# # Output-projection tail and merge stage: residual and layernorm transfers moved to the sync queue, residual and merge operand transfers ordered behind the weight loads

A Trainium2 kernel in Tile, reviewed for correctness before it was run.

## The reference

~~~python
import math
import jax, jax.numpy as jnp
from jax import lax
import numpy as np
D_MODEL = 2048
BATCH = 1
SEQ = 512
DEPTH = 1
DEC_BATCH = 8
DEC_SEQ = 4
PAST_LEN = 4096
PAGE_SIZE = 128
M_HEADS = 4
M_WIDTH = D_MODEL
M_HEAD_DIM = M_WIDTH // M_HEADS
M_CHUNK = 64
A_HEADS = 32
A_HEAD_DIM = 64
A_KV_HEADS = 4
A_GROUP = A_HEADS // A_KV_HEADS
A_WIDTH = A_HEADS * A_HEAD_DIM
A_KV_WIDTH = A_KV_HEADS * A_HEAD_DIM
WINDOW = 128
DN_ALPHA = (2.0 * DEPTH) ** 0.25
DN_BETA = (8.0 * DEPTH) ** -0.25
LN_EPS = 1e-5
SPLITS = (M_WIDTH, M_WIDTH, M_WIDTH, M_WIDTH, M_WIDTH,
          A_WIDTH, A_KV_WIDTH, A_KV_WIDTH, A_WIDTH,
          D_MODEL, D_MODEL,
          M_HEADS, M_HEADS)
SPLIT_SCALES = (1.0, 1.0, DN_BETA, 1.0, 1.0,
                1.0, 1.0, DN_BETA, 1.0,
                1.0, 1.0,
                1.0, 1.0)
IN_COLS = sum(SPLITS)
kernel_name = 'hybrid_mlstm_swa_decode_step'
def _layernorm(x, w, b):
    xf = x.astype(jnp.float32)
    mu = jnp.mean(xf, axis=-1, keepdims=True)
    var = jnp.mean(jnp.square(xf - mu), axis=-1, keepdims=True)
    return (xf - mu) * lax.rsqrt(var + LN_EPS) * w.astype(jnp.float32) + b.astype(jnp.float32)
def _alibi_slopes():
    return 2.0 ** (-8.0 * jnp.arange(1, A_HEADS + 1, dtype=jnp.float32) / A_HEADS)
def _in_proj(x, w_in, b_igate, b_fgate):
    B, T, _ = x.shape
    u = jnp.einsum('btd,dc->btc', x, w_in)
    parts = []
    start = 0
    for width in SPLITS:
        parts.append(u[..., start:start + width])
        start += width
    q_m, k_m, v_m, o_m, z_m, q_a, k_a, v_a, z_a, g_m, g_a, i_pre, f_pre = parts
    mh = lambda a: a.reshape(B, T, M_HEADS, M_HEAD_DIM)
    ig = (i_pre + b_igate).astype(jnp.float32)
    lf = jax.nn.log_sigmoid((f_pre + b_fgate).astype(jnp.float32))
    return (mh(q_m), mh(k_m), mh(v_m), o_m, z_m,
            q_a.reshape(B, T, A_KV_HEADS, A_GROUP, A_HEAD_DIM),
            k_a.reshape(B, T, A_KV_HEADS, A_HEAD_DIM),
            v_a.reshape(B, T, A_KV_HEADS, A_HEAD_DIM),
            z_a, g_m, g_a, ig, lf)
def _mlstm_chunk(carry, inp):
    C, n, m = carry
    q, k, v, ig, lf = inp
    L = q.shape[2]
    b = jnp.cumsum(lf, axis=-1)
    causal = jnp.tril(jnp.ones((L, L), dtype=bool))
    log_d = jnp.where(causal, b[..., :, None] - b[..., None, :] + ig[..., None, :], -jnp.inf)
    log_inter = b + m[..., None]
    m_row = jnp.maximum(jnp.max(log_d, axis=-1), log_inter)
    d = jnp.exp(log_d - m_row[..., None])
    inter = jnp.exp(log_inter - m_row)
    s = jnp.einsum('bhtd,bhsd->bhts', q, k) * d
    num = jnp.einsum('bhts,bhsd->bhtd', s, v) + inter[..., None] * jnp.einsum('bhtk,bhkv->bhtv', q, C)
    den = jnp.sum(s, axis=-1) + inter * jnp.einsum('bhtk,bhk->bht', q, n)
    h = num / jnp.maximum(jnp.abs(den), jnp.exp(-m_row))[..., None]
    b_last = b[..., -1]
    log_w = b_last[..., None] - b + ig
    m_new = jnp.maximum(b_last + m, jnp.max(log_w, axis=-1))
    w = jnp.exp(log_w - m_new[..., None])
    decay = jnp.exp(b_last + m - m_new)
    C_new = decay[..., None, None] * C + jnp.einsum('bhsk,bhsv->bhkv', w[..., None] * k, v)
    n_new = decay[..., None] * n + jnp.einsum('bhs,bhsk->bhk', w, k)
    return (C_new, n_new, m_new), h
def _mlstm(q, k, v, ig, lf, C0, n0, m0):
    B, T = q.shape[:2]
    L = math.gcd(M_CHUNK, T)
    nc = T // L
    def to_chunks(a):
        a = a.astype(jnp.float32).reshape((B, nc, L) + a.shape[2:])
        return jnp.moveaxis(jnp.moveaxis(a, 1, 0), 3, 2)
    qc = to_chunks(q) * (M_HEAD_DIM ** -0.5)
    carry0 = (C0.astype(jnp.float32), n0.astype(jnp.float32), m0.astype(jnp.float32))
    (C, n, m), h = lax.scan(_mlstm_chunk, carry0,
                            (qc, to_chunks(k), to_chunks(v), to_chunks(ig), to_chunks(lf)))
    h = jnp.swapaxes(jnp.moveaxis(h, 0, 1), 2, 3).reshape(B, T, M_HEADS, M_HEAD_DIM)
    return h, C, n, m
def _sink_attend(q, k, v, dist, valid, slopes, sinks):
    s = jnp.einsum('...qhgd,...khd->...hgqk', q, k).astype(jnp.float32) * (A_HEAD_DIM ** -0.5)
    s = s - slopes.reshape(A_KV_HEADS, A_GROUP)[:, :, None, None] * dist[..., None, None, :, :].astype(jnp.float32)
    s = jnp.where(valid[..., None, None, :, :], s, -jnp.inf)
    sink = jnp.broadcast_to(sinks.astype(jnp.float32).reshape(A_KV_HEADS, A_GROUP)[:, :, None, None],
                            s.shape[:-1] + (1,))
    p = jax.nn.softmax(jnp.concatenate([s, sink], axis=-1), axis=-1)[..., :-1]
    return jnp.einsum('...hgqk,...khd->...qhgd', p.astype(v.dtype), v)
def _swa_prompt(q, k, v, slopes, sinks):
    B, S = q.shape[:2]
    nb = S // WINDOW
    qb = q.reshape(B, nb, WINDOW, A_KV_HEADS, A_GROUP, A_HEAD_DIM)
    kb = k.reshape(B, nb, WINDOW, A_KV_HEADS, A_HEAD_DIM)
    vb = v.reshape(B, nb, WINDOW, A_KV_HEADS, A_HEAD_DIM)
    pad = ((0, 0), (1, 0), (0, 0), (0, 0), (0, 0))
    kk = jnp.concatenate([jnp.pad(kb, pad)[:, :-1], kb], axis=2)
    vv = jnp.concatenate([jnp.pad(vb, pad)[:, :-1], vb], axis=2)
    qi = jnp.arange(WINDOW)[:, None]
    kj = jnp.arange(2 * WINDOW)[None, :]
    dist = qi + WINDOW - kj
    blk = jnp.arange(nb)[:, None, None]
    valid = (dist >= 0) & (dist < WINDOW) & ((blk > 0) | (kj >= WINDOW))
    out = _sink_attend(qb, kk, vv, dist, valid, slopes, sinks)
    return out.reshape(B, S, A_WIDTH)
def _swa_sample(q, k_new, v_new, k_buf, v_buf, slopes, sinks):
    B, T = q.shape[:2]
    Wb = k_buf.shape[1]
    k_all = jnp.concatenate([k_buf.astype(k_new.dtype), k_new], axis=1)
    v_all = jnp.concatenate([v_buf.astype(v_new.dtype), v_new], axis=1)
    qi = jnp.arange(T)[:, None]
    kj = jnp.arange(Wb + T)[None, :]
    dist = Wb + qi - kj
    valid = (dist >= 0) & (dist < WINDOW)
    out = _sink_attend(q, k_all, v_all, dist, valid, slopes, sinks)
    return out.reshape(B, T, A_WIDTH), k_all[:, T:], v_all[:, T:]
def _merge(x, h_m, o_m, z_m, h_a, z_a, g_m, g_a, mlstm_norm_w, w_proj_m, w_proj_a, w_out, ln_w, ln_b):
    B, T, _ = x.shape
    mu = jnp.mean(h_m, axis=-1, keepdims=True)
    var = jnp.mean(jnp.square(h_m - mu), axis=-1, keepdims=True)
    hn = (h_m - mu) * lax.rsqrt(var + LN_EPS) * mlstm_norm_w.astype(jnp.float32).reshape(M_HEADS, M_HEAD_DIM)
    br_m = hn.reshape(B, T, M_WIDTH) * jax.nn.sigmoid(o_m) * jax.nn.silu(z_m)
    br_a = h_a * jax.nn.silu(z_a)
    y = (jax.nn.sigmoid(g_m) * jnp.einsum('btc,cd->btd', br_m, w_proj_m)
         + jax.nn.sigmoid(g_a) * jnp.einsum('btc,cd->btd', br_a, w_proj_a))
    out = jnp.einsum('btc,cd->btd', y, w_out)
    return _layernorm(DN_ALPHA * x + out, ln_w, ln_b).astype(x.dtype)
def setup_inputs(seed: int = 0) -> dict:
    key = jax.random.key(seed)
    ks = jax.random.split(key, 18)
    f32 = jnp.float32
    wb = min(WINDOW, PAST_LEN)
    col_scale = jnp.concatenate([jnp.full((w,), s, f32) for w, s in zip(SPLITS, SPLIT_SCALES)])
    return {
        'x_prompt': jax.random.normal(ks[0], (BATCH, SEQ, D_MODEL), f32),
        'x_sample': jax.random.normal(ks[1], (DEC_BATCH, DEC_SEQ, D_MODEL), f32),
        'state_mlstm_C': jax.random.normal(ks[2], (DEC_BATCH, M_HEADS, M_HEAD_DIM, M_HEAD_DIM), f32),
        'state_mlstm_n': jax.random.normal(ks[3], (DEC_BATCH, M_HEADS, M_HEAD_DIM), f32),
        'state_mlstm_m': 0.5 * jax.random.normal(ks[4], (DEC_BATCH, M_HEADS), f32),
        'state_attn_k': jax.random.normal(ks[5], (DEC_BATCH, wb, A_KV_HEADS, A_HEAD_DIM), f32),
        'state_attn_v': 0.6 * jax.random.normal(ks[6], (DEC_BATCH, wb, A_KV_HEADS, A_HEAD_DIM), f32),
        'w_in': jax.random.normal(ks[7], (D_MODEL, IN_COLS), f32) * (D_MODEL ** -0.5) * col_scale,
        'b_igate': 0.1 * jax.random.normal(ks[8], (M_HEADS,), f32),
        'b_fgate': jnp.linspace(3.0, 6.0, M_HEADS, dtype=f32) + 0.1 * jax.random.normal(ks[9], (M_HEADS,), f32),
        'mlstm_norm_w': 1.0 + 0.1 * jax.random.normal(ks[10], (M_WIDTH,), f32),
        'attn_sinks': 0.5 * jax.random.normal(ks[11], (A_HEADS,), f32),
        'w_proj_m': jax.random.normal(ks[12], (M_WIDTH, D_MODEL), f32) * (M_WIDTH ** -0.5) * DN_BETA,
        'w_proj_a': jax.random.normal(ks[13], (A_WIDTH, D_MODEL), f32) * (A_WIDTH ** -0.5) * DN_BETA,
        'w_out': jax.random.normal(ks[14], (D_MODEL, D_MODEL), f32) * (D_MODEL ** -0.5) * DN_BETA,
        'ln_w': 1.0 + 0.1 * jax.random.normal(ks[15], (D_MODEL,), f32),
        'ln_b': 0.1 * jax.random.normal(ks[16], (D_MODEL,), f32),
    }
def reference(x_prompt, x_sample, state_mlstm_C, state_mlstm_n, state_mlstm_m, state_attn_k, state_attn_v,
              w_in, b_igate, b_fgate, mlstm_norm_w, attn_sinks, w_proj_m, w_proj_a, w_out, ln_w, ln_b):
    slopes = _alibi_slopes()
    y_p = x_prompt
    for _ in range(DEPTH):
        (q_m, k_m, v_m, o_m, z_m, q_a, k_a, v_a, z_a, g_m, g_a, ig, lf) = _in_proj(y_p, w_in, b_igate, b_fgate)
        Bp, Sp = y_p.shape[:2]
        C0 = jnp.zeros((Bp, M_HEADS, M_HEAD_DIM, M_HEAD_DIM), jnp.float32)
        n0 = jnp.zeros((Bp, M_HEADS, M_HEAD_DIM), jnp.float32)
        m0 = jnp.zeros((Bp, M_HEADS), jnp.float32)
        h_m, C_p, n_p, m_p = _mlstm(q_m, k_m, v_m, ig, lf, C0, n0, m0)
        h_a = _swa_prompt(q_a, k_a, v_a, slopes, attn_sinks)
        buf = min(WINDOW, Sp)
        k_buf_p = k_a[:, Sp - buf:]
        v_buf_p = v_a[:, Sp - buf:]
        y_p = _merge(y_p, h_m, o_m, z_m, h_a, z_a, g_m, g_a, mlstm_norm_w, w_proj_m, w_proj_a, w_out, ln_w, ln_b)
    y_s = x_sample
    for _ in range(DEPTH):
        (q_m, k_m, v_m, o_m, z_m, q_a, k_a, v_a, z_a, g_m, g_a, ig, lf) = _in_proj(y_s, w_in, b_igate, b_fgate)
        h_m, C_s, n_s, m_s = _mlstm(q_m, k_m, v_m, ig, lf, state_mlstm_C, state_mlstm_n, state_mlstm_m)
        h_a, k_buf_s, v_buf_s = _swa_sample(q_a, k_a, v_a, state_attn_k, state_attn_v, slopes, attn_sinks)
        y_s = _merge(y_s, h_m, o_m, z_m, h_a, z_a, g_m, g_a, mlstm_norm_w, w_proj_m, w_proj_a, w_out, ln_w, ln_b)
    return (y_p, y_s, C_p, n_p, m_p, k_buf_p, v_buf_p, C_s, n_s, m_s, k_buf_s, v_buf_s)
_drawn_inputs = setup_inputs
def setup_inputs(seed=0):
    import zlib
    import numpy as np
    out = dict(_drawn_inputs(seed))
    spreads = {}
    factors = {'mlstm_norm_w': 8.0, 'attn_sinks': 8.0, 'w_proj_a': 3.275}
    for name, (base, spread) in spreads.items():
        noise = np.random.default_rng([zlib.crc32(name.encode()), seed]).standard_normal(out[name].shape)
        drawn = base * np.exp(spread * noise) if base else spread * noise
        out[name] = __import__('jax').numpy.asarray(drawn.astype(out[name].dtype))
    for name, factor in factors.items():
        out[name] = (out[name] * factor).astype(out[name].dtype)
    return out
~~~

## The kernel before

This version passed the check below.

Parts that the change does not touch are left out, as marked.

~~~python
from contextlib import ExitStack
import numpy as np
import concourse.bass as bass
from concourse import mybir
F32 = mybir.dt.float32
F32R = mybir.dt.float32r
AF = mybir.ActivationFunctionType
ALU = mybir.AluOpType
D = 2048
SEQ = 512
NB = 8
NTS = 4
NS = NB * NTS
T = SEQ + NS
KT = D // 128
MH = 4
MD = 512
AH = 32
KVH = 4
GRP = 8
HD = 64
QM, KM, VM, OM, ZM, QA, KA, VA_, ZA, GM, GA, GI = (
    0, 2048, 4096, 6144, 8192, 10240, 12288, 12544, 12800, 14848, 16896, 18944)
ALPHA = float(np.float32(2.0 ** 0.25))
EPS = 1e-5
NEG = -1.0e30
MSCALE = float(np.float32(MD ** -0.5))
SLOPES = [float(np.float32(2.0 ** (-8.0 * (h + 1) / AH))) for h in range(AH)]
# ... lines 29 to 53 left out
def _build(tc, nc, i, o, es):
    PSUM = bass.MemoryType.PSUM
    ALL = slice(0, 128)
    def pool(stack, name, bufs, space=None, side=None):
# ... lines 58 to 61 left out
        return stack.enter_context(tc.tile_pool(name=name, bufs=bufs, **kw))
    y_p, y_s, C_p, n_p, m_p, kb_p, vb_p, C_s, n_s, m_s, kb_s, vb_s = o
    V, A, G, PE = nc.vector, nc.scalar, nc.gpsimd, nc.tensor
# ... lines 65 to 76 left out
    def sm():
        return psB.tile([128, 512], F32, tag="sm", name=nm("sm"))
    def ev(n=T):
        return evp.tile([128, n], F32, tag="ev", name=nm("ev"))
# ... lines 81 to 100 left out
    cc = cst.tile([128, C_Q], F32, name="cc")
    nc.sync.dma_start(cc[:, C_ID:C_ID + 128], i["consts"][:, C_ID:C_ID + 128])
    ident = cc[:, C_ID:C_ID + 128]
    wn = cst.tile([128, 16], F32, name="wn")
    bi = cst.tile([4, 2], F32, name="bi")
    m0t = cst.tile([4, NB], F32, name="m0t")
    m0 = m0t[:]
    sinkb = cst.tile([128, AH], F32, name="sinkb")
    nsinkb = cst.tile([128, AH], F32, name="nsinkb")
    sinkc = cst.tile([128, 1], F32, name="sinkc")
    mh = cst.tile([128, 8], F32, name="mh")
    ones_r = cst.tile([128, 2], F32R, name="ones_r")
    colT1 = cst.tile([128, 5, 4, 4], F32, name="colT1")
    colT2 = cst.tile([128, 5, 3, 4], F32, name="colT2")
    nM = cst.tile([4, T], F32, name="nM")
    dcb = cst.tile([128, MH, NB], F32, name="dcb")
    dcc = cst.tile([8, MH], F32, name="dcc")
    m8r = cst.tile([128, 8], F32R, name="m8r")
    d_brm = dr.tile([16, 128, T], F32, name="d_brm")
    d_bra = dr.tile([16, 128, T], F32, name="d_bra")
    d_qa = dr.tile([16, 128, NS], F32, name="d_qa")
    d_ka = dr.tile([2, 128, T], F32, name="d_ka")
    d_vr = dr.tile([T, 256], F32, name="d_vr")
    d_ks = dr.tile([NS, 256], F32, name="d_ks")
    d_q = dr.tile([16, 128, T], F32, name="d_q")
    d_k = dr.tile([16, 128, T], F32, name="d_k")
    d_v = dr.tile([16, 128, T], F32, name="d_v")
    d_g = dr.tile([16, 128, T], F32, name="d_g")
    d_sgm = dr.tile([16, 128, T], F32, name="d_sgm")
    d_sga = dr.tile([16, 128, T], F32, name="d_sga")
    d_t = dr.tile([16, 128, T], F32, name="d_t")
    d_y = dr.tile([16, 128, T], F32, name="d_y")
    d_o = dr.tile([12, 128, T], F32, name="d_o")
    def kview(name):
        return i[name].rearrange("(kt p) c -> p kt c", p=128)
    win = kview("w_in")
    def load_part(raw, wv, c0, half, ks_=slice(0, 8)):
        state["load"] = nc.sync.dma_start(raw[:, ks_], wv[:, half * 8 + ks_.start:half * 8 + ks_.stop, c0:c0 + 128])
    def load_half(wv, c0, half):
        raw = wr.tile([128, 8, 128], F32, tag="raw", name=nm("raw"))
        load_part(raw, wv, c0, half)
        return raw
    def split(raw, p=None, tags=("wh", "wl"), parts=1):
        p = p or wp
        wh = p.tile([128, 8, 128], F32R, tag=tags[0], name=nm("wh"))
        wl = p.tile([128, 8, 128], F32R, tag=tags[1], name=nm("wl"))
# ... lines 147 to 150 left out
        return wh, wl
    def products(ps, half, wh, wl, xh, xl, cols, every=8):
        for kk in range(8):
            k = half * 8 + kk
# ... lines 155 to 160 left out
    EVEN = ((0, 0, 272), (1, 272, 272))
    def bank():
        return psA.tile([128, 512], F32, tag="bank", name=nm("bank"))
    def mm():
        return [bank(), bank()]
    def gemm(wv, c0, xh, xl, cols=EVEN, raws=(None, None), every=8, prio=0, before=None, parts=(1, 1)):
        ps = mm()
        for half in range(2):
# ... lines 169 to 177 left out
        return ps
    def halves(ps, ap, r=ALL):
        return [(ps[f][r, :HT], ap[:, f * HT:f * HT + HT]) for f in range(2)]
    def hilo(src, hi, lo, eng=None):
        A.copy(hi, src)
        (eng or V).tensor_tensor(out=lo, in0=src, in1=r32(hi), op=ALU.subtract)
    def act_tiles(p, s):
        return [p.tile([128, 4, T], F32R, tag="act", name=nm(s)) for _ in range(4)]
    def whole(tiles):
        return lambda k, c, w: tiles[k // 4][:, k % 4, c:c + w]
    HT = T // 2
    def quad(p, s):
        return [p.tile([128, 8, HT], F32R, tag="act", name=nm(s + n)) for n in "hl"]
    a11, a21 = quad(act, "a11"), quad(act, "a21")
    xk2 = [[act.tile([128, 4, T], F32R, tag="act", name=nm("xk2")) for _ in range(2)] for _ in range(2)]
# ... lines 193 to 201 left out
    S = {}
# ... lines 203 to 209 left out
    n2r = tx.tile([128, 8, HT], F32, name="n2r")[:]
    s1r, n3r = (act2.tile([128, 8, HT], F32, tag="act", name=nm("r"))[:] for _ in range(2))
# ... lines 212 to 219 left out
    for c0, n in ((0, 256), (256, 256), (512, 512), (1024, 512), (1536, 512)):
        if c0 < 1536:
            t_ = xr.tile([128, 4, n], F32, tag=f"x{n}", name=nm("xr"))[:]
        else:
            t_ = act2.tile([128, 8, HT], F32, tag="act", name=nm("xr"))[:].rearrange("p a b -> p (a b)")
# ... lines 225 to 227 left out
        if c0 == 256:
            raw0.append(load_half(win, VA_, 0))
            for c in range(0, D, 1024):
                xs_ = wr2.tile([128, 8, 128], F32, tag="raw2", name=nm("xs"))
# ... lines 232 to 273 left out
    def t5(dt=F32, n=T):
        return t544.tile([128, n], dt, tag="t544", name=nm("t"))
# ... lines 276 to 288 left out
    def gates_half(ps, half):
        raw = wr.tile([128, 8, 128], F32, tag="raw", name=nm("graw"))
        nc.sync.dma_start(raw[:, :, 0:8], win[:, half * 8:half * 8 + 8, GI:GI + 8])
        wa = wp.tile([128, 8, 128], F32R, tag="wh", name=nm("wga"))
        wb = wp.tile([128, 8, 128], F32R, tag="wl", name=nm("wgb"))
# ... lines 294 to 301 left out
        for kk in range(8):
            k = half * 8 + kk
            for n, (a, b) in enumerate(((wa, xh), (wb, xl))):
                for f, c, w in EVEN:
                    PE.matmul(ps[f][:, :w], a[:, kk], b(k, c, w),
                              start=(k == 0 and n == 0), stop=(k == 15 and n == 1))
    def gates(ps):
        def row(n=T):
            return t5(n=n)[:4]
# ... lines 311 to 471 left out
    def ahead_of_sums():
        return tc.high_priority(offset=500)
    def gates_between(half):
        with ahead_of_sums():
            gates_half(gates_ps, half)
# ... lines 477 to 495 left out
    XS = [quarter(a11), quarter(S["s1"]), quarter(S["n2"]), side_by_side(xk2, 0), quarter(S["n3"]), quarter(S["s4"]),
          side_by_side(xk2, HT)]
    BANK = [0, 1, 2, 0, 2, 1, 2]
    def raw2():
        return wr2.tile([128, 8, 128], F32, tag="raw2", name=nm("raw2"))
# ... lines 501 to 533 left out
    def gather(w, n):
        A0, D0, B0 = (w["bank", b][:, :HT] if ("bank", b) in w else None for b in range(3))
        sc = w["scale"]
        if n == 0:
            w["p1"] = pe_.tile([128, HT], F32, tag="p1", name=nm("p1"))
# ... lines 539 to 554 left out
        elif n == 5:
            V.scalar_tensor_tensor(c12, D0, sc, c12, op0=ALU.mult, op1=ALU.add)
        else:
            V.scalar_tensor_tensor(c21, B0, sc, p1, op0=ALU.mult, op1=ALU.subtract)
    AHEAD = 400
    def paired(work):
        steps = [(w, n) for w in work for n in range(7)]
        ready = 0
        with tc.issue_after(state["load"].ins):
            load_a(work[0])
            load_b(work[0])
        for at, (w, n) in enumerate(steps):
            while ready < min(at + 3, len(steps)):
                with tc.high_priority(offset=AHEAD):
                    prepare(*steps[ready])
                ready += 1
            p = at // 7 + 1
            if p < len(work):
                if n == 3:
                    load_a(work[p])
                elif n == 4:
                    load_b(work[p])
            half_product(w, n)
            with tc.high_priority(offset=AHEAD):
                gather(w, n)
            if n == 6:
# ... lines 581 to 587 left out
    def btile(p, shape, tag, dt=F32):
        return bp[p].tile(shape, dt, tag=tag, name=nm(tag))
    def scores_tile():
        return btile("bs", [128, 4, 256], "s")
    def kv_head(kvh):
        kk, r = kvh // 2, (kvh % 2) * 64
        raw = scores_tile()
        kraw = raw[:, 0:2].rearrange("p a b -> p (a b)")
        vraw = blk(raw[:, 2])
        for half in (0, 64):
            nc.sync.dma_start(kraw[half:half + 64], d_ka[kk, r:r + 64, 0:SEQ])
        nc.sync.dma_start(vraw, d_vr[0:SEQ, kvh * 64:kvh * 64 + 64].rearrange("(b p) c -> p b c", p=128))
        k1, k2 = btile("b1", [128, SEQ], "k1", F32R), btile("b1", [128, SEQ], "k2", F32R)
        VA = btile("b1", [128, 4, 128], "VA", F32R)
# ... lines 602 to 604 left out
    def attention(k, qs, sz, kv):
# ... lines 606 to 608 left out
        for a in range(2):
            nb = btile("b1", [128, 256], f"nb{a}")
            A.activation(nb[:], cc[:, C_DIST:C_DIST + 256], AF.Copy, scale=SLOPES[2 * k + a])
            s_ = scores_tile()
            mx, mn, sums = (btile("bm", [128, 4], t_) for t_ in ("mx", "mn", "sums"))
            h = slice(2 * k + a, 2 * k + a + 1)
            for j in range(4):
                if j % 2 == 0:
                    pp = sm()
                w0 = 128 if j == 0 else 0
                c0, k0 = (j % 2) * 256, max(j - 1, 0) * 128
                for n, kx in enumerate((k1, k2)):
                    PE.matmul(pp[:, c0 + w0:c0 + 256], qs[a][:, j * 128:j * 128 + 128], kx[:, k0:k0 + 256 - w0],
                              start=(n == 0), stop=(n == 1))
# ... lines 623 to 627 left out
        for a in range(2):
            s_, mx, mn, sums, h = st[a]
            for j in range(4):
                sj = s_[:, j, 128 if j == 0 else 0:256]
                A.activation(sj, sj, AF.Exp, bias=mn[:, j:j + 1], scale=-1.0, accum_out=sums[:, j:j + 1])
            A.activation(mx[:], mn[:], AF.Exp, bias=sinkb[:, h])
            V.tensor_tensor(out=sums[:], in0=sums[:], in1=mx[:], op=ALU.add)
            V.reciprocal(sums[:], sums[:])
            for j in range(4):
                sj = s_[:, j, 128 if j == 0 else 0:256]
                A.activation(sj, sj, AF.Copy, scale=sums[:, j:j + 1])
            yield
        yield
        for a in range(2):
            s_ = st[a][0]
            ph, pl = (btile("bt", [128, 7, 128], t_, F32R) for t_ in ("ph", "pl"))
            for m0_, m1_ in ((0, 4), (4, 7)):
                pt = sm()
                for m in range(m0_, m1_):
                    b, own = m // 2, m % 2 == 0
                    PE.transpose(pt[:, (m - m0_) * 128:(m - m0_) * 128 + 128],
                                 s_[:, b, 128:256] if own else s_[:, b + 1, 0:128], ident)
                n = m1_ - m0_
                hilo(blk(pt[:, 0:n * 128], n), ph[:, m0_:m1_], pl[:, m0_:m1_])
# ... lines 652 to 654 left out
            for b in range(4):
                n = 256 if b < 3 else 128
                for m, p_ in enumerate((ph, pl)):
                    PE.matmul(po[:, b * 128:b * 128 + n], VA[:, b], p_[:, 2 * b:2 * b + n // 128],
                              start=(b == 0 and m == 0), stop=(b == 3 and m == 1), skip_group_check=True)
# ... lines 660 to 670 left out
    def end_qz(k):
        def end(o1, o2):
            until(lambda: state["open"] and state["done"] == k)
            qs = []
            with tc.high_priority(offset=AHEAD):
                for a in range(2):
                    q = btile("bq", [128, T], "q", F32R)
# ... lines 678 to 688 left out
    def attentions():
        while gates_ in live:
            yield
        esG.close()
        with tc.issue_after(state["gates_end"].ins):
            V.tensor_scalar(nsinkb[:], sinkb[:], -1.0, None, op0=ALU.mult)
        with tc.issue_after(state["load"].ins):
            for src, dst in ((d_ks, kb_s), (d_vr[SEQ:T], vb_s)):
                nc.sync.dma_start(dst[:, 124:128].rearrange("b t k d -> b t (k d)"),
# ... lines 698 to 718 left out
    def sample_attention():
        t1, t2 = pool(esT, "t1", 1), pool(esT, "t2", 1)
        gas = t1.tile([128, 16, NS], F32, name="gas")
        qraw = t1.tile([128, 2, GRP, NS], F32, name="qraw")
        qas = t1.tile([128, 2, NB, GRP, NTS], F32, name="qas")
        kas = t1.tile([128, 2, NS], F32, name="kas")
        vas = t1.tile([32, 256], F32, name="vas")
# ... lines 726 to 728 left out
        for kvh in range(KVH):
            half = slice((kvh % 2) * 64, (kvh % 2) * 64 + 64)
            for a in range(2):
                nc.sync.dma_start(qraw[half, kvh // 2, a::2],
                                  d_qa[kvh * 4:kvh * 4 + 4, a * 64:a * 64 + 64].rearrange("k p t -> p k t"))
        kb = t1.tile([128, NB, 256], F32, name="kb")
        vb = t1.tile([128, NB, 256], F32, name="vb")
        nc.sync.dma_start(kb[:], i["state_attn_k"].rearrange("b t k d -> t b (k d)"))
        nc.sync.dma_start(vb[:], i["state_attn_v"].rearrange("b t k d -> t b (k d)"))
        E = t1.tile([128, NB, 132], F32, name="E")
        En = t1.tile([128, 9 * NS], F32, name="En")
        G.memset(En[:], 0.0)
        st = t1.tile([128, 4, NB], F32, name="sast")
# ... lines 742 to 745 left out
        def keysT(b2_):
            kTs = []
            for bb in range(2):
# ... lines 749 to 751 left out
                kT = t1.tile([128, 2, 128], F32, tag=f"kT{bb}", name=nm("kT"))
# ... lines 753 to 788 left out
        def weightsT(b2_):
            PTs = []
            for bb in range(2):
# ... lines 792 to 794 left out
                PE.transpose(pt[:32, 128:256], En[:, b * NS:b * NS + NS], ident)
                p_, t_ = (t1, "kT") if b2_ % 2 else (t2, "PT")
                PT = p_.tile([128, 2, 128], F32, tag=f"{t_}{bb}", name=nm("PT"))
                A.copy(PT[:, 0], pt[:, 0:128])
# ... lines 799 to 801 left out
        def values_of(b2_, PTs):
# ... lines 803 to 808 left out
            O = t2.tile([128, 2, HD], F32, tag="O", name=nm("O"))
# ... lines 810 to 838 left out
    def layernorm_rows(n, den, em, parts, hn, w):
        s = w.tile([128, 16], F32, tag="lns", name=nm("lns"))[:n]
        st = w.tile([128, 2, 6], F32, tag="lnst", name=nm("lnst"))[:n]
        V.scalar_tensor_tensor(s[:, 0:1], den, -1.0, em, op0=ALU.mult, op1=ALU.max)
        V.tensor_tensor(out=s[:, 0:1], in0=den, in1=s[:, 0:1], op=ALU.max)
        V.reciprocal(s[:, 0:1], s[:, 0:1])
        for n_, part in enumerate(parts):
            V.bn_stats(st[:, n_], part)
        V.bn_aggr(s[:, 2:4], st[:, 0:len(parts)])
# ... lines 848 to 862 left out
    def st1(shape, tag, dt=F32, p="s1p"):
        return sp[p].tile(shape, dt, tag=tag, name=nm(tag))
    def w512():
        return sp["sw"].tile([128, 512], F32, tag="w", name=nm("w"))
    def load_C(h, b):
        ct = sp["sC"].tile([128, 4, 512], F32, tag="C", name=nm("C"))
        nc.sync.dma_start(ct[:], i["state_mlstm_C"][b, h].rearrange("(c p) v -> p c v", p=128))
        return ct
    def sample_prep(h, r):
        qs = st1([128, 4, NS], "qs", p="sw")
        ks_, vs = (st1([128, 4, NS], t_) for t_ in ("ks", "vs"))
        hc = slice(h * 4, h * 4 + 4)
        for t_, d_ in ((qs, d_q), (ks_, d_k), (vs, d_v)):
            nc.sync.dma_start(t_[:], d_[hc, :, SEQ:T].rearrange("c p t -> p c t"))
        nh_ = w512()
        nh = nh_[:8]
# ... lines 879 to 957 left out
    def sample_head(h):
# ... lines 959 to 962 left out
        def store():
            with tc.issue_after(state["load"].ins):
                for dst, src in stores:
                    nc.sync.dma_start(dst, src)
            stores.clear()
        for b in range(NB):
# ... lines 969 to 974 left out
            for j in range(4 + b % 2):
                yield
                if j == 0:
                    store()
                elif j == 2 and b + 1 < NB:
                    with tc.issue_after(state["load"].ins):
                        nxt = load_C(h, b + 1)
            if b == 0:
                pC = sm()
            with tc.high_priority(offset=3000):
                for c in range(4):
                    PE.matmul(pC[c * 32:c * 32 + 32, :], qz[:, c], ct[:, c],
# ... lines 987 to 1003 left out
    def samples():
# ... lines 1005 to 1014 left out
        for k in range(PF):
            st = pf.tile([128, T], F32, tag="pf", name=nm("pf"))
# ... lines 1017 to 1025 left out
    def end_oz(k):
        def end(o, z_):
            sg = st1([128, T], "sz", p="pz")
            A.activation(sg[:], z_[:], AF.Sigmoid)
            A.activation(o[:], o[:], AF.Sigmoid)
            V.scalar_tensor_tensor(sg[:], z_[:], wn[:, k:k + 1], sg[:], op0=ALU.mult, op1=ALU.mult)
            G.tensor_tensor(out=sg[:], in0=sg[:], in1=o[:], op=ALU.mult)
            nc.sync.dma_start(d_g[k], sg[:])
        return end
    def end_gates(dA, ctA, dB, ctB):
# ... lines 1036 to 1047 left out
    def vkq(h):
        for c0, d_, sc in ((VM, d_v, 1.0), (KM, d_k, 1.0), (QM, d_q, MSCALE)):
            for c in (0, 2):
                k = h * 4 + c
                e = end_store(d_, k, d_, k + 1)
                if c == 2 and d_ is d_q:
                    e = after(e, lambda: chain_.extend((h,) if h < MH - 1 else (h, None)))
                yield pair(c0 + k * 128, c0 + k * 128 + 128, e, sc)
    def oz(h):
        for c in range(4):
            k = h * 4 + c
            e = end_oz(k)
            yield pair(OM + k * 128, ZM + k * 128, after(e, lambda: gated.append(h)) if c == 3 else e)
    def end_keys(o1, o2):
        for kk, o_ in enumerate((o1, o2)):
            spawn(attn_keys(kk, o_))
    merge_gates = [pair(GA + ct * 128, GM + ct * 128, end_gates(d_sga, ct, d_sgm, ct)) for ct in range(16)]
    fill = merge_gates[:7] + [w for h in range(2) for w in vkq(h)]
    work = [pair(KA, KA + 128, end_keys)] + [fill.pop(0) for _ in range(3)]
# ... lines 1067 to 1084 left out
    def branch(src, p, tmp, ahead=()):
        hs, los = act_tiles(p, "bh"), act_tiles(p, "bl")
        def steps():
            for k in range(KT):
                if k < len(ahead):
                    st = ahead[k]
                else:
                    st = tmp(k)
                    nc.sync.dma_start(st[:], src[k])
# ... lines 1094 to 1109 left out
    def t5(dt=F32):
        return t544.tile([128, 512], dt, tag="t544", name=nm("t"))
    def f5(dt=F32):
        return wA2.tile([128, 512], dt, tag="f5", name=nm("f"))
    vh = wA1.tile([128, 4, 2, 258], F32R, name="vh")
    vl = wA1.tile([128, 4, 2, 258], F32R, name="vl")
    ph = wA1.tile([128, 1280], F32R, name="ph")
    pl = wA1.tile([128, 1280], F32R, name="pl")
    dm = wA1.tile([128, 1280], F32, name="dm")
    npc = wA1.tile([128, 16], F32, name="npc")
    G.memset(r32(vh[:, :, :, 256:258]), 1.0)
    G.memset(r32(vl[:, :, :, 256:258]), 0.0)
    POFF = [0, 512, 896, 1152]
# ... lines 1123 to 1129 left out
    def keys(h, c, kt):
# ... lines 1131 to 1136 left out
        kwh = wA2.tile([128, 512], F32R, tag="kwh", name=nm("kwh"))
        kwl = wA2.tile([128, 512], F32R, tag="kwl", name=nm("kwl"))
# ... lines 1139 to 1141 left out
        for b in range(4):
            for n, (a, b_) in enumerate(((kwh, vh), (kwh, vl), (kwl, vh))):
                for f, pp in enumerate((p0, p1)):
                    PE.matmul(pp[:, 0:258], a[:, b * 128:b * 128 + 128], b_[:, b, f],
                              start=(b == 0 and n == 0), stop=(b == 3 and n == 2))
# ... lines 1147 to 1151 left out
    def decays(h):
# ... lines 1153 to 1158 left out
        for b in range(4):
            for j in range(b, 4):
                src = dg if j == b else pbs
                off = POFF[b] + (j - b) * 128
                A.activation(dm[:, off:off + 128], src[:, j * 128:j * 128 + 128], AF.Exp,
                             bias=colT1[:, b, j - b, h:h + 1])
            yield
    def cells(h, kh, kl, qh, ql):
        hns = []
        for bs_ in ((0,), (1,), (2, 3)):
            for b in bs_:
                n = SEQ - b * 128
                pp = sm()
                for c in range(4):
                    for m, (x_, y_) in enumerate(((kh, qh), (kh, ql), (kl, qh))):
                        PE.matmul(pp[:, 0:n], x_[c][:, b * 128:b * 128 + 128], y_[c][:, b * 128:SEQ],
                                  start=(c == 0 and m == 0), stop=(c == 3 and m == 2))
# ... lines 1176 to 1179 left out
        for js in ((0, 1), (2,), (3,)):
            for j in js:
                p0, p1 = sm(), sm()
                for b in range(j + 1):
                    off = POFF[b] + (j - b) * 128
                    for n, (x_, y_) in enumerate(((ph, vh), (ph, vl), (pl, vh))):
                        for f, pp in enumerate((p0, p1)):
                            PE.matmul(pp[:, 0:258], x_[:, off:off + 128], y_[:, b, f],
                                      start=(b == 0 and n == 0), stop=(b == j and n == 2))
# ... lines 1189 to 1200 left out
    def load4(d_, h):
        out = []
        for c in range(4):
            t_ = t5()
            nc.sync.dma_start(t_[:], d_[h * 4 + c][:, 0:SEQ])
            out.append(t_)
        return out
    def mlstm():
# ... lines 1209 to 1247 left out
    def c5t():
        return c5.tile([128, T], F32, tag="c5", name=nm("c5"))
    wm, wa_, wo = kview("w_proj_m"), kview("w_proj_a"), kview("w_out")
    spawn(mlstm())
    bmh = None
    for ct in range(16):
        sg = c5t()
        nc.sync.dma_start(sg[:], d_sga[ct])
        ps = gemm(wa_, ct * 128, bah, bal, every=2)
        for p_, s_ in halves(ps, sg):
            V.tensor_tensor(out=s_, in0=p_, in1=s_, op=ALU.mult)
        nc.sync.dma_start(d_t[ct], sg[:])
        if bmh is None and (not live or ct == 15):
            drain()
            esA.close()
            es3, esE = ExitStack(), ExitStack()
            act3 = pool(es3, "act3", 8)
            bm_, bmh, bml, g_ = branch(d_brm, act3, lambda k: c5t() if k % 2 else ev())
            spawn(g_)
            c6 = pool(esE, "c6", 2)
# ... lines 1268 to 1271 left out
    def operand_sums(src, to, p):
        def load(k):
            t_ = tx.tile([128, 2, T], F32, tag="tx", name=nm("tx"))
            G.dma_start(out=t_[:], in_=src[k:k + 9:8].rearrange("k p t -> p k t"))
            return t_
        ahead = [load(0), load(1)]
        for k in range(8):
            for _ in range(2):
                yield
            t_ = ahead.pop(0)
            r11, r21, r12, r22 = (t_[:, a, c:c + HT] for a in range(2) for c in (0, HT))
            V.tensor_tensor(out=r22, in0=r22, in1=r21, op=ALU.subtract)
            V.scalar_tensor_tensor(r21, r11, -1.0, r21, op0=ALU.mult, op1=ALU.subtract)
            V.tensor_tensor(out=r11, in0=r11, in1=r22, op=ALU.subtract)
            V.tensor_tensor(out=r12, in0=r12, in1=r11, op=ALU.subtract)
            for name, r_ in (("s1", r22), ("n2", r11), ("n3", r21), ("s4", r12)):
                if name not in to:
                    to[name] = quad(p, name)
                hilo(r_, to[name][0][:, k], to[name][1][:, k])
            if k < 6:
                ahead.append(load(k + 2))
    def operands(tiles, sums):
        low = [t[2:] for t in tiles]
        return [side_by_side(tiles, 0), quarter(sums["s1"]), quarter(sums["n2"]), side_by_side(low, 0),
                quarter(sums["n3"]), quarter(sums["s4"]), side_by_side(low, HT)]
    def merged(ct):
        sg, tt = c5t(), c6.tile([128, T], F32, tag="c6", name=nm("c6"))
        nc.sync.dma_start(sg[:], d_sgm[ct])
        nc.sync.dma_start(tt[:], d_t[ct])
        def merge(parts):
            for f, p_ in enumerate(parts):
                V.tensor_tensor(out=sg[:, f * HT:f * HT + HT], in0=p_, in1=sg[:, f * HT:f * HT + HT], op=ALU.mult)
            V.tensor_tensor(out=sg[:], in0=sg[:], in1=tt[:], op=ALU.add)
            return sg
        return merge
    M = {}
    spawn(operand_sums(d_brm, M, act))
    for ct in range(4):
        merge = merged(ct)
        sg = merge([p_[:, :HT] for p_ in gemm(wm, ct * 128, bmh, bml, every=4, prio=AHEAD)])
        nc.sync.dma_start(d_y[ct], sg[:])
    drain()
    XM = operands(bm_, M)
    def end_merge(ct):
        def end(o1, o2):
            for c, o in ((ct, o1), (ct + 1, o2)):
                sg = merged(c)([o[:, 0:HT], o[:, HT:T]])
                nc.sync.dma_start(d_y[c], sg[:])
        return end
    paired([dict(wv=wm, x=XM, cA=ct * 128, cB=ct * 128 + 128, scale=1.0, acc=True, end=end_merge(ct)) for ct in range(4, 14, 2)])
    state["end"] = None
    esR.close()
    tx = pool(esE, "ty", 6)
    yh_, yl_ = act_tiles(act, "yh"), act_tiles(act, "yl")
    yh, yl = whole(yh_), whole(yl_)
    def back():
        for k in range(14):
            t_ = tx.tile([128, T], F32, tag="ty", name=nm("ty"))
            nc.sync.dma_start(t_[:], d_y[k])
            hilo(t_[:], yh_[k // 4][:, k % 4], yl_[k // 4][:, k % 4])
            if k % 2:
                yield
    spawn(back())
    for ct in range(14, 16):
        merge = merged(ct)
        sg = merge([p_[:, :HT] for p_ in gemm(wm, ct * 128, bmh, bml, every=4, prio=AHEAD)])
        nc.sync.dma_start(d_y[ct], sg[:])
        hilo(sg[:], yh_[ct // 4][:, ct % 4], yl_[ct // 4][:, ct % 4])
    drain()
    esE.close()
    esR, esT = ExitStack(), ExitStack()
    wr2, pe_ = pool(esR, "wr2d", 3), pool(esR, "ped", 1)
    tx = pool(esT, "txd", 2)
    Y = {}
    spawn(operand_sums(d_y, Y, act3))
    for ct in range(4):
        ps = gemm(wo, ct * 128, yh, yl, every=4, prio=AHEAD)
        ot = ev()
        for p_, o_ in halves(ps, ot):
            A.copy(o_, p_)
        nc.sync.dma_start(d_o[ct], ot[:])
    drain()
    esT.close()
    esD = ExitStack()
    d0 = pool(esD, "d0", 1, side="left")
    z0 = d0.tile([128, 4, 512], F32, name="z0")
    zs = d0.tile([128, 512], F32, name="zs")[:]
    stt = d0.tile([128, 5, 4, 6], F32, name="stt")
    mv = d0.tile([128, 5, 4], F32, name="mv")
    ys_rows = y_s.rearrange("b t d -> (b t) d")
    xrows = i["x_prompt"][0].rearrange("(t p) d -> p t d", p=128)
    def zcol(c0, n):
        return z0[:, :, c0:c0 + n] if c0 < 512 else state["zr"][:, :, c0 - 512:c0 - 512 + n]
    def load_rows(q, eng=nc.sync):
        r, cs = slice(q * 32, q * 32 + 32), slice(q * 512, q * 512 + 512)
        eng.dma_start(out=zcol(q * 512, 512), in_=xrows[:, :, cs])
        eng.dma_start(out=zs[r], in_=xs_src[:, cs])
    def load_ln():
        for name in ("ln_w", "ln_b"):
            state[name] = pk.tile([128, D], F32, tag="pk", name=nm("pk"))
            G.dma_start(out=state[name][:], in_=i[name].partition_broadcast(128))
    CUT = ((0, 0, 256), (1, 256, 288))
    def add_residual(ct, ot, lo, hi):
        zt = zcol(ct * 128, 128)
        pt = sm()
        nb_ = min(hi, 4) - lo
        for t in range(lo, min(hi, 4)):
            PE.transpose(pt[:, (t - lo) * 128:(t - lo) * 128 + 128], ot[:, t * 128:t * 128 + 128], ident)
        V.scalar_tensor_tensor(zt[:, lo:lo + nb_], zt[:, lo:lo + nb_], ALPHA, blk(pt[:, 0:nb_ * 128], nb_),
                               op0=ALU.mult, op1=ALU.add)
        if hi == 5:
            q, c0 = ct // 4, (ct % 4) * 128
            r = slice(q * 32, q * 32 + 32)
            pt2 = sm()
            PE.transpose(pt2[:32, 0:128], ot[:, SEQ:T], ident)
            V.scalar_tensor_tensor(zs[r, c0:c0 + 128], zs[r, c0:c0 + 128], ALPHA, pt2[:32, 0:128],
                                   op0=ALU.mult, op1=ALU.add)
    def stats(lo, hi, c4):
        for t in range(lo, min(hi, 4)):
            V.bn_stats(stt[:, t, c4], zcol(c4 * 512, 512)[:, t])
    def evac(ot, ps, parts=(0, 1)):
        for f, c, w in CUT:
            if f in parts:
                A.copy(ot[:, c:c + w], ps[f][:, :w])
    def residual_task(ct, ot):
        add_residual(ct, ot, 0, 5)
# ... lines 1398 to 1400 left out
    def moments(t):
        m = mv[:, t]
        if t < 4:
            V.bn_aggr(m[:, 0:2], stt[:, t])
            V.tensor_scalar(m[:, 1:2], m[:, 1:2], EPS, None, op0=ALU.add)
        else:
            V.bn_stats(stt[:, t, 0], zs)
            V.bn_aggr(m[:, 0:2], stt[:, t, 0:1])
            V.scalar_tensor_tensor(m[:, 1:2], m[:, 0:1], m[:, 0:1], m[:, 1:2], op0=ALU.mult, op1=ALU.add)
# ... lines 1410 to 1415 left out
    def finish(t, cuts=(0, 512, 1280, D), by_transfer=False):
        m, r_ = mv[:, t, 0:1], mv[:, t, 2:3]
        if t == 4:
            V.scalar_tensor_tensor(zs, zs, m, lwq, op0=ALU.subtract, op1=ALU.mult)
            V.scalar_tensor_tensor(zs, zs, r_, lbq, op0=ALU.mult, op1=ALU.add)
            for q in range(4):
                nc.sync.dma_start(ys_rows[:, q * 512:q * 512 + 512], zs[q * 32:q * 32 + 32])
            return
        lw, lb = state["ln_w"], state["ln_b"]
        parts = [(slice(a, b), zcol(a, b - a)[:, t]) for a, b in zip(cuts, cuts[1:])]
        for c, zt in parts:
            V.scalar_tensor_tensor(zt, zt, m, lw[:, c], op0=ALU.subtract, op1=ALU.mult)
# ... lines 1428 to 1430 left out
        for c, zt in parts:
            if not by_transfer:
                V.scalar_tensor_tensor(zt, zt, r_, lb[:, c], op0=ALU.mult, op1=ALU.add)
            (nc.scalar if t in (1, 2) else nc.sync).dma_start(y_p[0, t * 128:t * 128 + 128, c], zt)
    def tail_task(ct, ot):
        add_residual(ct, ot, 2, 5)
        yield
    def add_rows(t):
        zt = zcol(D - G3 * 128, G3 * 128)[:, t]
        V.scalar_tensor_tensor(zt, zt, ALPHA, rows[t][:, 0:G3 * 128], op0=ALU.mult, op1=ALU.add)
        stats(t, t + 1, 3)
        moments(t)
    rows = {}
    def rows_of(t, meanwhile):
        ps = rows[t] = sm()
        for k in range(KT):
            if k == 2:
                meanwhile()
            yk = slice(t * 128, t * 128 + 128)
            hi, lo = yh_[k // 4][:, k % 4, yk], yl_[k // 4][:, k % 4, yk]
            for n, (a, p) in enumerate(((hi, 0), (hi, 1), (lo, 0))):
                PE.matmul(ps[:, 0:G3 * 128], a, w3[k // 8][p][:, k % 8].rearrange("p g c -> p (g c)"),
                          start=(k == 0 and n == 0), stop=(k == KT - 1 and n == 2))
    G3 = 3
    def end_park(ct):
        def end(o1, o2):
            for c, o in ((ct, o1), (ct + 1, o2)):
                nc.sync.dma_start(d_o[c], o[:])
        return end
    def plain_back():
        for ct in range(4):
            t_ = c5t()
            with tc.issue_after(state["load"].ins):
                nc.sync.dma_start(t_[:], d_o[ct])
            for _ in range(2):
                yield
            add_residual(ct, t_, 0, 5)
        yield
        stats(0, 4, 0)
    def fetch(lo, hi):
        t_ = pk.tile([128, 3, T], F32, tag="pk", name=nm("pk"))
        G.dma_start(out=t_[:, 0:hi - lo], in_=d_o[lo:hi].rearrange("k p t -> p k t"))
        parked.extend(t_[:, j] for j in range(hi - lo))
    def pairs_back():
        for ct in range(4, 12):
            yield
            add_residual(ct, parked[ct - 4], 0, 5)
            if ct == 6:
                fetch(10, 12)
            elif ct % 4 == 3:
                yield
                stats(0, 4, ct // 4)
        load_ln()
    load_rows(0)
    spawn(plain_back())
    YM = operands((yh_, yl_), Y)
    paired([dict(wv=wo, x=YM, cA=ct * 128, cB=ct * 128 + 128, scale=1.0, acc=True, end=end_park(ct)) for ct in range(4, 12, 2)])
    state["end"] = None
    drain()
    esR.close()
    es3.close()
    esC.close()
    d1 = pool(esD, "d1", 1)
    pk = pool(esD, "pk", 2)
    wD = pool(esD, "wD", 1)
    state["zr"] = d1.tile([128, 4, 1536], F32, name="zr")
    parked = []
    load_rows(1, G)
    fetch(4, 7)
    fetch(7, 10)
    load_rows(2, G)
    load_rows(3, G)
    spawn(pairs_back())
    ps = gemm(wo, 12 * 128, yh, yl, cols=CUT, every=4, prio=AHEAD)
    ot = ev()
    evac(ot, ps)
    spawn(residual_task(12, ot))
    w3 = [[wD.tile([128, 8, G3, 128], F32R, name=nm("w3")) for p in range(2)] for half in range(2)]
    for g in range(G3):
        ct = 16 - G3 + g
        ps = sm()
        for half in range(2):
            raw = load_half(wo, ct * 128, half)
            wh, wl = (w[:, :, g] for w in w3[half])
            with tc.high_priority(offset=AHEAD):
                hilo(raw[:], wh, wl)
            products([ps], half, wh, wl, yh, yl, ((0, 256, 288),), every=4)
        ot = ev()
        A.copy(ot[:, 256:T], ps[:, 0:288])
        if g < G3 - 1:
            spawn(tail_task(ct, ot))
    def room(tag):
        return wp.tile([128, 8, 128], F32, tag=tag, name=nm("room"))[:].rearrange("p a b -> p (a b)")
    lq, cm = room("wh"), room("wh")
    lwq, lbq, cq = lq[:, 0:512], lq[:, 512:1024], cm[:, 0:128]
    nc.sync.dma_start(cq, i["consts"][:, C_Q:C_Q + 128])
    for q in range(4):
        r, cs = slice(q * 32, q * 32 + 32), slice(q * 512, q * 512 + 512)
        nc.sync.dma_start(lwq[r], i["ln_w"][cs].partition_broadcast(32))
        nc.sync.dma_start(lbq[r], i["ln_b"][cs].partition_broadcast(32))
    rows_of(0, lambda: (add_residual(15, ot, 2, 5), stats(2, 4, 3), [moments(t) for t in (2, 3, 4)], finish(2, by_transfer=True), finish(3), finish(4)))
    rows_of(1, lambda: (add_rows(0), finish(0)))
    add_rows(1)
    finish(1, (0, 512, 1024, 1536, D))
    drain()
    esD.close()
_INS = ["x_prompt", "x_sample", "state_mlstm_C", "state_mlstm_n", "state_mlstm_m", "state_attn_k", "state_attn_v",
        "w_in", "b_igate", "b_fgate", "mlstm_norm_w", "attn_sinks", "w_proj_m", "w_proj_a", "w_out", "ln_w", "ln_b"]
_OUTS = [(1, SEQ, D), (NB, NTS, D), (1, MH, MD, MD), (1, MH, MD), (1, MH), (1, 128, KVH, HD), (1, 128, KVH, HD),
         (NB, MH, MD, MD), (NB, MH, MD), (NB, MH), (NB, 128, KVH, HD), (NB, 128, KVH, HD)]
def kernel(**inputs):
# ... lines 1542 to 1546 left out
    for name in _INS:
        a = np.ascontiguousarray(inputs[name])
        arrays[f"in_{name}"] = a
        args[name] = nc.dram_tensor(f"in_{name}", a.shape, mybir.dt.from_np(a.dtype), kind="ExternalInput").ap()
    c = constants()
    arrays["in_consts"] = c
    args["consts"] = nc.dram_tensor("in_consts", c.shape, F32, kind="ExternalInput").ap()
    outs = [nc.dram_tensor(f"out_{n}", s, F32, kind="ExternalOutput").ap() for n, s in enumerate(_OUTS)]
    with tile.TileContext(nc, schedule_with_timeline_sim=True) as tc:
        build(tc, nc, args, outs)
    r = run_bass_kernel_spmd(nc, [arrays], core_ids=[0])
    return tuple(r.results[0][f"out_{n}"] for n in range(len(_OUTS)))
~~~

## The change

The change moves the tail's residual rows, parked output tiles and layernorm vectors from the GpSimd DMA queue to the sync queue. It uses `tc.issue_after(state["load"].ins)` so that the residual rows and parked output tiles queue behind the weight loads that TensorE needs first. The first three weight halves of the tail are requested before the old pools close, and the remaining transfers are spread over the `g` loop close to where they are consumed. The merge operands get the same ordering, and the background tasks are re-paced to match.

~~~diff
--- before.py
+++ after.py
@@ -1295,10 +1295,11 @@
         return [side_by_side(tiles, 0), quarter(sums["s1"]), quarter(sums["n2"]), side_by_side(low, 0),
                 quarter(sums["n3"]), quarter(sums["s4"]), side_by_side(low, HT)]
     def merged(ct):
         sg, tt = c5t(), c6.tile([128, T], F32, tag="c6", name=nm("c6"))
-        nc.sync.dma_start(sg[:], d_sgm[ct])
-        nc.sync.dma_start(tt[:], d_t[ct])
+        with tc.issue_after(state["load"].ins):
+            nc.sync.dma_start(sg[:], d_sgm[ct])
+            nc.sync.dma_start(tt[:], d_t[ct])
         def merge(parts):
             for f, p_ in enumerate(parts):
                 V.tensor_tensor(out=sg[:, f * HT:f * HT + HT], in0=p_, in1=sg[:, f * HT:f * HT + HT], op=ALU.mult)
             V.tensor_tensor(out=sg[:], in0=sg[:], in1=tt[:], op=ALU.add)
@@ -1361,16 +1362,16 @@
     ys_rows = y_s.rearrange("b t d -> (b t) d")
     xrows = i["x_prompt"][0].rearrange("(t p) d -> p t d", p=128)
     def zcol(c0, n):
         return z0[:, :, c0:c0 + n] if c0 < 512 else state["zr"][:, :, c0 - 512:c0 - 512 + n]
-    def load_rows(q, eng=nc.sync):
+    def load_rows(q):
         r, cs = slice(q * 32, q * 32 + 32), slice(q * 512, q * 512 + 512)
-        eng.dma_start(out=zcol(q * 512, 512), in_=xrows[:, :, cs])
-        eng.dma_start(out=zs[r], in_=xs_src[:, cs])
+        nc.sync.dma_start(zcol(q * 512, 512), xrows[:, :, cs])
+        nc.sync.dma_start(zs[r], xs_src[:, cs])
     def load_ln():
         for name in ("ln_w", "ln_b"):
             state[name] = pk.tile([128, D], F32, tag="pk", name=nm("pk"))
-            G.dma_start(out=state[name][:], in_=i[name].partition_broadcast(128))
+            nc.sync.dma_start(state[name][:], i[name].partition_broadcast(128))
     CUT = ((0, 0, 256), (1, 256, 288))
     def add_residual(ct, ot, lo, hi):
         zt = zcol(ct * 128, 128)
         pt = sm()
@@ -1461,23 +1462,24 @@
         for ct in range(4):
             t_ = c5t()
             with tc.issue_after(state["load"].ins):
                 nc.sync.dma_start(t_[:], d_o[ct])
-            for _ in range(2):
+            for _ in range(5):
                 yield
             add_residual(ct, t_, 0, 5)
         yield
         stats(0, 4, 0)
     def fetch(lo, hi):
         t_ = pk.tile([128, 3, T], F32, tag="pk", name=nm("pk"))
-        G.dma_start(out=t_[:, 0:hi - lo], in_=d_o[lo:hi].rearrange("k p t -> p k t"))
+        nc.sync.dma_start(t_[:, 0:hi - lo], d_o[lo:hi].rearrange("k p t -> p k t"))
         parked.extend(t_[:, j] for j in range(hi - lo))
     def pairs_back():
         for ct in range(4, 12):
             yield
             add_residual(ct, parked[ct - 4], 0, 5)
             if ct == 6:
-                fetch(10, 12)
+                with tc.issue_after(state["load"].ins):
+                    fetch(10, 12)
             elif ct % 4 == 3:
                 yield
                 stats(0, 4, ct // 4)
         load_ln()
@@ -1486,32 +1488,37 @@
     YM = operands((yh_, yl_), Y)
     paired([dict(wv=wo, x=YM, cA=ct * 128, cB=ct * 128 + 128, scale=1.0, acc=True, end=end_park(ct)) for ct in range(4, 12, 2)])
     state["end"] = None
     drain()
+    raws = [load_half(wo, ct * 128, half) for ct, half in ((12, 0), (12, 1), (13, 0))]
     esR.close()
     es3.close()
     esC.close()
     d1 = pool(esD, "d1", 1)
     pk = pool(esD, "pk", 2)
     wD = pool(esD, "wD", 1)
     state["zr"] = d1.tile([128, 4, 1536], F32, name="zr")
     parked = []
-    load_rows(1, G)
-    fetch(4, 7)
-    fetch(7, 10)
-    load_rows(2, G)
-    load_rows(3, G)
+    with tc.issue_after(state["load"].ins):
+        load_rows(1)
+        fetch(4, 7)
     spawn(pairs_back())
-    ps = gemm(wo, 12 * 128, yh, yl, cols=CUT, every=4, prio=AHEAD)
+    ps = gemm(wo, 12 * 128, yh, yl, cols=CUT, prio=AHEAD, raws=raws[:2])
     ot = ev()
     evac(ot, ps)
     spawn(residual_task(12, ot))
     w3 = [[wD.tile([128, 8, G3, 128], F32R, name=nm("w3")) for p in range(2)] for half in range(2)]
     for g in range(G3):
         ct = 16 - G3 + g
         ps = sm()
-        for half in range(2):
-            raw = load_half(wo, ct * 128, half)
+        raws = [raws[2] if (g, half) == (0, 0) else load_half(wo, ct * 128, half) for half in range(2)]
+        with tc.issue_after(state["load"].ins):
+            if g == 0:
+                fetch(7, 10)
+                load_rows(2)
+            elif g == 1:
+                load_rows(3)
+        for half, raw in enumerate(raws):
             wh, wl = (w[:, :, g] for w in w3[half])
             with tc.high_priority(offset=AHEAD):
                 hilo(raw[:], wh, wl)
             products([ps], half, wh, wl, yh, yl, ((0, 256, 288),), every=4)
~~~

## The check

The check is the build for the chip, then a run in the instruction-level simulator with its race detector on. The run must end, and the outputs must be finite and agree with the reference within bounds. The ways it can end:

A. it passes
B. a data race: two accesses to the same memory (SBUF, PSUM or DRAM) that nothing orders, a PSUM bank conflict among them
C. a semaphore race: a wait that different increments can meet, or an increment or clear that is not ordered with a wait and can change what the wait sees
D. deadlock or hang: instructions wait on each other for ever, whether the build finds the cycle, the simulator stops, or the run times out
E. NaN or inf turns up in an output or on the way
F. wrong values: finite, but they differ from the reference by more than the check allows
G. a read of memory that was never written or still holds another tile's data, or an access out of bounds
H. the build refuses the kernel: no space, an operand or instruction that the hardware rules do not allow, or a check of the builder such as low-precision accumulation
I. the chip stops the program with an error

## The review, before the run

Dependencies follow the order in which the Python code emits instructions. A moved load must therefore still be emitted before its reader. The readers are generators that advance inside `products`, so the steps have to be counted.

**Step pacing.** The stepping helper is not shown. `while gates_ in live: yield`, and tail tasks spawned one `g` ahead of use, fit a helper that advances every live task once per step. With `every=8` the gemm of block 12 gives 2 steps. Each `g` with `every=4` gives 4, so the steps are 1-2 (gemm), 3-6 (g=0), 7-10 (g=1) and 11-14 (g=2).

**`parked` and `pk` (2 buffers).** `pairs_back` does block 4 at step 2, blocks 5, 6 and 7 at steps 3, 4 and 5, and blocks 8 to 11 at steps 7 to 10. It calls `load_ln()` at step 11.
- `fetch(7, 10)` is emitted before step 3, so `parked[3]` exists at step 5.
- `fetch(10, 12)` comes at step 4, after `fetch(7, 10)`, so the list order holds.
- It reuses the slot of `fetch(4, 7)`, whose readers were emitted before it. Safe.
- `load_ln` comes before `finish`. Safe.

**`zr` and `zs`, residual rows.**
- Blocks 4-7 need `load_rows(1)`, emitted before `spawn(pairs_back())`. Safe.
- Blocks 8-11 start at step 7 and need `load_rows(2)`, emitted at g=0. Safe.
- Blocks 12-15 need `load_rows(3)`, now under `elif g == 1:`.
- Blocks 13 and 14 run as tail tasks from g=1 and g=2, and block 15 later. Safe.
- Block 12 is the exception. `spawn(residual_task(12, ot))` stands before the `g` loop, and the task's first statement is `add_residual(ct, ot, 0, 5)` with no yield ahead of it. It runs at step 3, inside the products of g=0, while `load_rows(3)` is emitted only after step 6.

At step 3, `zt = zcol(12 * 128, 128)` is `zr[:, :, 1024:1152]`. Only `load_rows(1)` (columns 0:512) and `load_rows(2)` (512:1024) have been emitted. `V.scalar_tensor_tensor(zt[:, lo:lo + nb_], zt[:, lo:lo + nb_], ALPHA, ...)` therefore reads columns that no DMA has written. The same call reads `zs[96:128, 0:128]`, also filled only by `load_rows(3)`.

No wait can repair this. The tracker sees the later DMA as an overwrite and holds it until the vector instruction is done. `zr` sits in a pool opened after `esR`, `es3` and `esC` close, so its bytes most likely still belong to earlier tiles, and the simulator refuses such a read. Were it let through, the later load would replace block 12's sum with bare `x`. The old code emitted `load_rows(3, G)` before the gemm.

Only a helper that ran `pairs_back` to its end before touching the next task would avoid this. The busy-wait on `gates_` argues against that, as does rotation, which also reaches the task during g=0.

**Weight halves.** The comprehension reads the old `raws[2]` before the name is rebound. At g=0 it is block 13 half 0, paired with a fresh half 1. `raws[:2]` feeds block 12. Correct.

**Deadlock.** The `wr` depth is hidden. Even with two buffers the third load waits only for the split of the first, which needs none of the delayed transfers. `issue_after` edges always point to earlier instructions. `merged` waits behind a load whose slot does not depend on the merge. No cycle found.

**DMA rules.** The moved transfers are plain copies or broadcasts from DRAM, with no cast or accumulate. The Trainium skill, "DMA: Bandwidth & Descriptors", allows these from the sync queue.

**PSUM and numerics.** Accumulation flags and operand splits are unchanged.

**`plain_back`.** Five yields only delay the work, and `drain()` finishes it before the pools close.

The place that deserves the least trust is block 12's residual against `load_rows(3)`.

Chances: A 10%, B 2%, C 1%, D 6%, E 5%, F 5%, G 67%, H 4%, I 0%.

Forecast: G

## The result

The version read memory that it had not written, or went out of bounds.

~~~text
RuntimeError: Attempt to read data for sbuf tensor zr_28678 (id: 2984) accessed memory that's potentially conflicting with
  - s1h_3629_27219 (line 190, 
~~~

## The repair

A later version passed the same check. Against the failing version:

~~~diff
--- before.py
+++ after.py
@@ -1499,38 +1499,43 @@
     state["zr"] = d1.tile([128, 4, 1536], F32, name="zr")
     parked = []
     with tc.issue_after(state["load"].ins):
         load_rows(1)
         fetch(4, 7)
     spawn(pairs_back())
     ps = gemm(wo, 12 * 128, yh, yl, cols=CUT, prio=AHEAD, raws=raws[:2])
     ot = ev()
     evac(ot, ps)
-    spawn(residual_task(12, ot))
+    later = [residual_task(12, ot)]
     w3 = [[wD.tile([128, 8, G3, 128], F32R, name=nm("w3")) for p in range(2)] for half in range(2)]
     for g in range(G3):
         ct = 16 - G3 + g
         ps = sm()
         raws = [raws[2] if (g, half) == (0, 0) else load_half(wo, ct * 128, half) for half in range(2)]
         with tc.issue_after(state["load"].ins):
             if g == 0:
                 fetch(7, 10)
                 load_rows(2)
             elif g == 1:
                 load_rows(3)
+        if g == 1:
+            for task in later:
+                spawn(task)
         for half, raw in enumerate(raws):
             wh, wl = (w[:, :, g] for w in w3[half])
             with tc.high_priority(offset=AHEAD):
                 hilo(raw[:], wh, wl)
             products([ps], half, wh, wl, yh, yl, ((0, 256, 288),), every=4)
         ot = ev()
         A.copy(ot[:, 256:T], ps[:, 0:288])
-        if g < G3 - 1:
+        if g == 0:
+            later.append(tail_task(ct, ot))
+        elif g < G3 - 1:
             spawn(tail_task(ct, ot))
     def room(tag):
         return wp.tile([128, 8, 128], F32, tag=tag, name=nm("room"))[:].rearrange("p a b -> p (a b)")
     lq, cm = room("wh"), room("wh")
     lwq, lbq, cq = lq[:, 0:512], lq[:, 512:1024], cm[:, 0:128]
     nc.sync.dma_start(cq, i["consts"][:, C_Q:C_Q + 128])
     for q in range(4):
         r, cs = slice(q * 32, q * 32 + 32), slice(q * 512, q * 512 + 512)
         nc.sync.dma_start(lwq[r], i["ln_w"][cs].partition_broadcast(32))
~~~

## Which parts matter

Each of these was run through the same check:

- only the part of the repair at lines 1508 to 1508 (from `spawn(residual_task(12, ot))`) of the failing version: gave wrong values ("output 0 (1, 512, 2048): relative error 1.031e-01 (under 2e-2 is asked for); farthest at (0, 462, 1597): -3.460292339324951 for -5.569357395172119 / output 1 (8, 4, 2048): relative error 1.021e-01 (under 2e-2 is asked for); farthest at (0, 0, 1552): 1.9782880544662476 for 3.7267751693725586 / output 2 (1, 4, 512, 512): relative error 2.342e-06 (under 2e-2 is asked for); farthest at (0, 3, 275, 434): -2.3923840522766113 for -2.3924083709716797")
- the repair without its part at lines 1520 to 1520 (from `for half, raw in enumerate(raws):`) of the failing version: gave wrong values ("output 0 (1, 512, 2048): relative error 1.269e-01 (under 2e-2 is asked for); farthest at (0, 462, 1597): -3.5070912837982178 for -5.569357395172119 / output 1 (8, 4, 2048): relative error 1.453e-01 (under 2e-2 is asked for); farthest at (0, 0, 1552): 2.010516405105591 for 3.7267751693725586 / output 2 (1, 4, 512, 512): relative error 2.342e-06 (under 2e-2 is asked for); farthest at (0, 3, 275, 434): -2.3923840522766113 for -2.3924083709716797")
- the repair without its part at lines 1527 to 1527 (from `if g < G3 - 1:`) of the failing version: passed the check

## Why

**The fault.** Block 12's residual task is emitted ahead of the load that fills its operand. Before the `g` loop stands `spawn(residual_task(12, ot))`. The task's first statement is `add_residual(ct, ot, 0, 5)`, with no yield before it. There `zt = zcol(ct * 128, 128)` is `zr[:, :, 1024:1152]`, because 12 * 128 - 512 = 1024. Only `load_rows(3)` loads those columns, and the change put it under `elif g == 1:`. The version before emitted `load_rows(3, G)` before the gemm of block 12.

**Order of events.**
- `load_rows(1)` is emitted (columns 0:512), then the gemm, then the spawn.
- At g=0, `load_rows(2)` is emitted (512:1024).
- The products of g=0 advance the background tasks, and block 12's `V.scalar_tensor_tensor(zt[:, lo:lo + nb_], ...)` is emitted there.
- At g=1, `load_rows(3)` is emitted. It follows the reader, so it can only be ordered as a later overwrite.

`zr` is opened after `esR`, `es3` and `esC` close, in space that earlier tiles used. Its third part had no write ahead of the read, so those bytes still belonged to another tile. The simulator names one, `s1h_3629_27219`. The name prefix and line 190 fit `quad`, which names tiles `nm(s + n)`. A tile of `operand_sums` in `act3`, which `es3.close()` releases, would fit.

**The repair.** The task is kept aside in `later = [residual_task(12, ot)]`. The loop `for task in later:` spawns it at g=1, after `load_rows(3)` and before the products. The write is now emitted before the read, so the dependency runs the right way. This is a cure, since block 12 adds onto loaded rows.

**What the runs of parts decide.**
- With only the line 1508 part, the task is never spawned. The refusal is gone and the values are wrong, so block 12's task was the only reader that made the check stop. Columns 1597 and 1552 both lie in block 12 (1536 to 1663).
- Without the part at 1520, blocks 12 and 13 are both never spawned. The squared error grows by (0.1269/0.1031)² ≈ 1.5 in output 0 and (0.1453/0.1021)² ≈ 2.0 in output 1. That fits `tail_task`, which covers half the prompt rows and all sample rows of block 13.
- Without the part at 1527 the check passes. Deferring block 13 is not needed: spawned at the end of g=0, it first runs in g=1, behind `load_rows(3)`.

So the parts at 1508 and 1520 are the repair.

**Unrelated.** The repair leaves the sync queue for the transfers, the `issue_after` blocks, the five yields in `plain_back` and the early `raws` as they are, and it passes. Moving `load_rows(3)` into the g=0 branch should also remove the fault (not run).

**Not settled.** The message is cut off, so it gives neither the columns nor the reading instruction. The stepping helper is left out, so the exact step of the read is a count that rests on a guess. Whether the matching read of `zs[96:128, 0:128]` would also have been refused is not shown.

## On a chip

Yes, by the code: VectorE would add onto leftover bytes, and the later `load_rows(3)`, ordered behind that read, would overwrite the result with bare `x`. Block 12 would lose its projection and its `ALPHA` scale, and the layernorm statistics of those rows would shift. This rests on the emission order in the code; no run on a chip is shown.

## The review in hindsight

The review was right, in cause and in letter. The deciding step was to set the emission point of each `load_rows` beside the first step of each task that reads its columns. Block 12 came out as the exception: "It runs at step 3, inside the products of g=0, while `load_rows(3)` is emitted only after step 6." It also gave the form of the refusal, bytes that "most likely still belong to earlier tiles", and the message confirms it.

It called blocks 13 and 14 safe because their tail tasks first run at g=1 and g=2. The run without the part at 1527 bears this out for block 13.

The step numbers rested on a hidden helper, which the review said. One case was left open, a helper that finishes `pairs_back` first, and the run rules it out.

## What to carry to other kernels

When a load is moved later in the code, list every reader of its bytes, including generators spawned earlier whose bodies run inside other calls. Compare the point where each reader is emitted with the new place of the load, block by block. Where dependencies follow emission order, a load placed after its reader becomes an overwrite, and no wait repairs that. When a task is taken out of a spawn, check that something still spawns it: two of the partial repairs failed with wrong values for that reason.
